# MoE expert phase: storage for the overflow rows' activations across the conditional blocks, and the schedule of weight prefetch into the ring of raw tiles

A Trainium2 kernel in Tile, reviewed for correctness before it was run.

## The reference

~~~python
import math
import jax
import jax.numpy as jnp
from jax import lax
import numpy as np
D_MODEL = 1024
BATCH = 1
SEQ = 256
DEPTH = 2
CHUNK = 64
Q_BLOCK = 128
HEAD_DIM = 64
N_HEADS_SB = 8
N_HEADS_DIFF = 4
N_HEADS_CHUNK = D_MODEL // HEAD_DIM
D_SB = N_HEADS_SB * HEAD_DIM
D_DIFF = N_HEADS_DIFF * 2 * HEAD_DIM
D_MIX = D_SB + D_DIFF
D_IN_EVEN = 3 * D_SB + 3 * D_DIFF
ROPE_THETA = 500000.0
ROT_DIM = HEAD_DIM // 4
LEFT_CHUNKS = 8
BAND = (LEFT_CHUNKS + 1) * CHUNK
REL_CLIP = 128
N_REL = 2 * REL_CLIP + 1
D_FF_DENSE = 2816
N_EXPERTS = 8
TOP_K = 2
D_FF_EXPERT = 3584
RMS_EPS = 1e-6
N_EVEN = (DEPTH + 1) // 2
N_ODD = DEPTH // 2
kernel_name = 'hybrid_stickbreak_diff_chunkband_moe_trunk'
F32 = jnp.float32
def rms_norm(x, g):
    xf = x.astype(F32)
    y = xf * lax.rsqrt(jnp.mean(xf * xf, axis=-1, keepdims=True) + RMS_EPS)
    return (y * g.astype(F32)).astype(x.dtype)
def rope_tables(positions):
    inv_freq = ROPE_THETA ** (-jnp.arange(0, ROT_DIM, 2, dtype=F32) / ROT_DIM)
    ang = positions.astype(F32)[..., None] * inv_freq
    return jnp.cos(ang)[:, None], jnp.sin(ang)[:, None]
def partial_rope(x, cos, sin):
    half = ROT_DIM // 2
    x1 = x[..., :half].astype(F32)
    x2 = x[..., half:ROT_DIM].astype(F32)
    rot = jnp.concatenate([x1 * cos - x2 * sin, x2 * cos + x1 * sin], axis=-1)
    return jnp.concatenate([rot.astype(x.dtype), x[..., ROT_DIM:]], axis=-1)
def split_heads(t, n):
    b, s, _ = t.shape
    return t.reshape(b, s, n, -1).transpose(0, 2, 1, 3)
def merge_heads(o):
    b, h, s, d = o.shape
    return o.transpose(0, 2, 1, 3).reshape(b, s, h * d)
def to_query_blocks(q):
    b, h, s, d = q.shape
    return jnp.moveaxis(q.reshape(b, h, s // Q_BLOCK, Q_BLOCK, d), 2, 0)
def from_query_blocks(o):
    nb, b, h, qb, d = o.shape
    return jnp.moveaxis(o, 0, 2).reshape(b, h, nb * qb, d)
def stick_breaking_attention(q, k, v):
    s_len = q.shape[2]
    nb = s_len // Q_BLOCK
    scale = HEAD_DIM ** -0.5
    k_idx = jnp.arange(s_len)
    def block(args):
        q_blk, start = args
        z = jnp.einsum('bhqd,bhkd->bhqk', q_blk, k, preferred_element_type=F32) * scale
        t_idx = start + jnp.arange(Q_BLOCK)
        past = k_idx[None, :] < t_idx[:, None]
        log_stay = jnp.where(past, jax.nn.log_sigmoid(-z), 0.0)
        between = lax.cumsum(log_stay, axis=3, reverse=True) - log_stay
        w = jnp.where(past, jnp.exp(jax.nn.log_sigmoid(z) + between), 0.0)
        return jnp.einsum('bhqk,bhkd->bhqd', w.astype(v.dtype), v)
    out = lax.map(block, (to_query_blocks(q), jnp.arange(nb, dtype=jnp.int32) * Q_BLOCK))
    return from_query_blocks(out)
def differential_attention(q, k, v, lam):
    b, h, _, s_len, d = q.shape
    nb = s_len // Q_BLOCK
    scale = HEAD_DIM ** -0.5
    k_chunk = jnp.arange(s_len) // CHUNK
    q_blocks = jnp.moveaxis(q.reshape(b, h, 2, nb, Q_BLOCK, d), 3, 0)
    def block(args):
        q_blk, start = args
        sc = jnp.einsum('bhmqd,bhmkd->bhmqk', q_blk, k, preferred_element_type=F32) * scale
        t_chunk = (start + jnp.arange(Q_BLOCK)) // CHUNK
        visible = k_chunk[None, :] <= t_chunk[:, None]
        p = jax.nn.softmax(jnp.where(visible, sc, -jnp.inf), axis=-1)
        w = p[:, :, 0] - lam * p[:, :, 1]
        return jnp.einsum('bhqk,bhkv->bhqv', w.astype(v.dtype), v)
    out = lax.map(block, (q_blocks, jnp.arange(nb, dtype=jnp.int32) * Q_BLOCK))
    return from_query_blocks(out)
def chunk_band_attention(q, k, v, rel_table):
    b, h, s_len, d = q.shape
    nc = s_len // CHUNK
    pad = LEFT_CHUNKS * CHUNK
    scale = HEAD_DIM ** -0.5
    k_pad = jnp.pad(k, ((0, 0), (0, 0), (pad, 0), (0, 0)))
    v_pad = jnp.pad(v, ((0, 0), (0, 0), (pad, 0), (0, 0)))
    i = jnp.arange(CHUNK)
    j = jnp.arange(BAND)
    rel = jnp.clip(pad + i[:, None] - j[None, :], -REL_CLIP, REL_CLIP) + REL_CLIP
    bias = rel_table[:, rel].astype(F32)
    q_chunks = jnp.moveaxis(q.reshape(b, h, nc, CHUNK, d), 2, 0)
    def chunk(args):
        q_c, c = args
        start = c * CHUNK
        k_band = lax.dynamic_slice_in_dim(k_pad, start, BAND, axis=2)
        v_band = lax.dynamic_slice_in_dim(v_pad, start, BAND, axis=2)
        sc = jnp.einsum('bhqd,bhkd->bhqk', q_c, k_band, preferred_element_type=F32) * scale + bias
        valid = (start - pad + j) >= 0
        p = jax.nn.softmax(jnp.where(valid[None, None, None, :], sc, -jnp.inf), axis=-1)
        return jnp.einsum('bhqk,bhkd->bhqd', p.astype(v.dtype), v_band)
    out = lax.map(chunk, (q_chunks, jnp.arange(nc, dtype=jnp.int32)))
    return jnp.moveaxis(out, 0, 2).reshape(b, h, s_len, d)
def even_mixer(h, cos, sin, w_in, q_norm, k_norm, lam_q1, lam_k1, lam_q2, lam_k2, subln, w_out, layer):
    b, s, _ = h.shape
    proj = h @ w_in
    cuts = [D_SB, 2 * D_SB, 3 * D_SB, 3 * D_SB + D_DIFF, 3 * D_SB + 2 * D_DIFF]
    q_sb, k_sb, v_sb, q_df, k_df, v_df = jnp.split(proj, cuts, axis=-1)
    o_sb = stick_breaking_attention(split_heads(q_sb, N_HEADS_SB), split_heads(k_sb, N_HEADS_SB),
                                    split_heads(v_sb, N_HEADS_SB))
    qd = partial_rope(rms_norm(split_heads(q_df, 2 * N_HEADS_DIFF), q_norm), cos, sin)
    kd = partial_rope(rms_norm(split_heads(k_df, 2 * N_HEADS_DIFF), k_norm), cos, sin)
    qd = qd.reshape(b, N_HEADS_DIFF, 2, s, HEAD_DIM)
    kd = kd.reshape(b, N_HEADS_DIFF, 2, s, HEAD_DIM)
    vd = split_heads(v_df, N_HEADS_DIFF)
    lam_init = 0.8 - 0.6 * math.exp(-0.3 * layer)
    lam = (jnp.exp(jnp.sum(lam_q1.astype(F32) * lam_k1.astype(F32)))
           - jnp.exp(jnp.sum(lam_q2.astype(F32) * lam_k2.astype(F32))) + lam_init)
    o_df = rms_norm(differential_attention(qd, kd, vd, lam), subln) * (1.0 - lam_init)
    merged = jnp.concatenate([merge_heads(o_sb), merge_heads(o_df)], axis=-1)
    return merged @ w_out
def odd_mixer(h, w_qkv, q_norm, k_norm, rel_table, w_out):
    q, k, v = jnp.split(h @ w_qkv, 3, axis=-1)
    q = rms_norm(split_heads(q, N_HEADS_CHUNK), q_norm)
    k = rms_norm(split_heads(k, N_HEADS_CHUNK), k_norm)
    o = chunk_band_attention(q, k, split_heads(v, N_HEADS_CHUNK), rel_table)
    return merge_heads(o) @ w_out
def swiglu(h, w_gate, w_up, w_down):
    return (jax.nn.silu(h @ w_gate) * (h @ w_up)) @ w_down
def moe_swiglu(h, w_router, we_gate, we_up, we_down):
    b, s, d = h.shape
    t = h.reshape(b * s, d)
    logits = (t @ w_router).astype(F32)
    top_val, top_idx = lax.top_k(logits, TOP_K)
    gates = jax.nn.softmax(top_val, axis=-1)
    combine = jnp.einsum('tk,tke->te', gates, jax.nn.one_hot(top_idx, N_EXPERTS, dtype=F32))
    y = jnp.zeros_like(t)
    for e in range(N_EXPERTS):
        y = y + combine[:, e:e + 1].astype(t.dtype) * swiglu(t, we_gate[e], we_up[e], we_down[e])
    return y.reshape(b, s, d)
def setup_inputs(seed: int = 0) -> dict:
    key = jax.random.key(seed)
    ks = jax.random.split(key, 32)
    def nrm(k, shape, scale):
        return jax.random.normal(k, shape, F32) * scale
    def gain(k, shape):
        return 1.0 + 0.02 * jax.random.normal(k, shape, F32)
    x = nrm(ks[0], (BATCH, SEQ, D_MODEL), 1.0)
    offsets = jax.random.randint(ks[1], (BATCH, 1), 0, 16, dtype=jnp.int32) * CHUNK
    positions = offsets + jnp.arange(SEQ, dtype=jnp.int32)[None, :]
    return {
        'x': x,
        'positions': positions,
        'ev_attn_norm': gain(ks[2], (N_EVEN, D_MODEL)),
        'ev_w_in': nrm(ks[3], (N_EVEN, D_MODEL, D_IN_EVEN), D_MODEL ** -0.5),
        'ev_q_norm': gain(ks[4], (N_EVEN, HEAD_DIM)),
        'ev_k_norm': gain(ks[5], (N_EVEN, HEAD_DIM)),
        'ev_lambda_q1': nrm(ks[6], (N_EVEN, HEAD_DIM), 0.1),
        'ev_lambda_k1': nrm(ks[7], (N_EVEN, HEAD_DIM), 0.1),
        'ev_lambda_q2': nrm(ks[8], (N_EVEN, HEAD_DIM), 0.1),
        'ev_lambda_k2': nrm(ks[9], (N_EVEN, HEAD_DIM), 0.1),
        'ev_subln': gain(ks[10], (N_EVEN, 2 * HEAD_DIM)),
        'ev_w_out': nrm(ks[11], (N_EVEN, D_MIX, D_MODEL), D_MIX ** -0.5),
        'ev_ffn_norm': gain(ks[12], (N_EVEN, D_MODEL)),
        'ev_w_gate': nrm(ks[13], (N_EVEN, D_MODEL, D_FF_DENSE), D_MODEL ** -0.5),
        'ev_w_up': nrm(ks[14], (N_EVEN, D_MODEL, D_FF_DENSE), D_MODEL ** -0.5),
        'ev_w_down': nrm(ks[15], (N_EVEN, D_FF_DENSE, D_MODEL), D_FF_DENSE ** -0.5),
        'od_attn_norm': gain(ks[16], (N_ODD, D_MODEL)),
        'od_w_qkv': nrm(ks[17], (N_ODD, D_MODEL, 3 * N_HEADS_CHUNK * HEAD_DIM), D_MODEL ** -0.5),
        'od_q_norm': gain(ks[18], (N_ODD, HEAD_DIM)),
        'od_k_norm': gain(ks[19], (N_ODD, HEAD_DIM)),
        'od_rel_bias': nrm(ks[20], (N_ODD, N_HEADS_CHUNK, N_REL), 0.5),
        'od_w_out': nrm(ks[21], (N_ODD, N_HEADS_CHUNK * HEAD_DIM, D_MODEL), (N_HEADS_CHUNK * HEAD_DIM) ** -0.5),
        'od_ffn_norm': gain(ks[22], (N_ODD, D_MODEL)),
        'od_router': nrm(ks[23], (N_ODD, D_MODEL, N_EXPERTS), D_MODEL ** -0.5),
        'od_we_gate': nrm(ks[24], (N_ODD, N_EXPERTS, D_MODEL, D_FF_EXPERT), D_MODEL ** -0.5),
        'od_we_up': nrm(ks[25], (N_ODD, N_EXPERTS, D_MODEL, D_FF_EXPERT), D_MODEL ** -0.5),
        'od_we_down': nrm(ks[26], (N_ODD, N_EXPERTS, D_FF_EXPERT, D_MODEL), D_FF_EXPERT ** -0.5),
    }
def reference(x, positions, ev_attn_norm, ev_w_in, ev_q_norm, ev_k_norm, ev_lambda_q1, ev_lambda_k1,
              ev_lambda_q2, ev_lambda_k2, ev_subln, ev_w_out, ev_ffn_norm, ev_w_gate, ev_w_up, ev_w_down,
              od_attn_norm, od_w_qkv, od_q_norm, od_k_norm, od_rel_bias, od_w_out, od_ffn_norm, od_router,
              od_we_gate, od_we_up, od_we_down):
    cos, sin = rope_tables(positions)
    for layer in range(DEPTH):
        i = layer // 2
        if layer % 2 == 0:
            x = x + even_mixer(rms_norm(x, ev_attn_norm[i]), cos, sin, ev_w_in[i], ev_q_norm[i], ev_k_norm[i],
                               ev_lambda_q1[i], ev_lambda_k1[i], ev_lambda_q2[i], ev_lambda_k2[i],
                               ev_subln[i], ev_w_out[i], layer)
            x = x + swiglu(rms_norm(x, ev_ffn_norm[i]), ev_w_gate[i], ev_w_up[i], ev_w_down[i])
        else:
            x = x + odd_mixer(rms_norm(x, od_attn_norm[i]), od_w_qkv[i], od_q_norm[i], od_k_norm[i],
                              od_rel_bias[i], od_w_out[i])
            x = x + moe_swiglu(rms_norm(x, od_ffn_norm[i]), od_router[i], od_we_gate[i], od_we_up[i],
                               od_we_down[i])
    return x
_drawn_inputs = setup_inputs
def setup_inputs(seed=0):
    import zlib
    import numpy as np
    out = dict(_drawn_inputs(seed))
    spreads = {}
    factors = {'ev_lambda_k2': 3.366,
     'ev_ffn_norm': 3.0,
     'od_attn_norm': 2.9,
     'od_q_norm': 8.0,
     'od_k_norm': 3.564,
     'od_ffn_norm': 7.288}
    for name, (base, spread) in spreads.items():
        noise = np.random.default_rng([zlib.crc32(name.encode()), seed]).standard_normal(out[name].shape)
        drawn = base * np.exp(spread * noise) if base else spread * noise
        out[name] = jnp.asarray(drawn.astype(out[name].dtype))
    for name, factor in factors.items():
        out[name] = (out[name] * factor).astype(out[name].dtype)
    return out
~~~

## The kernel before

This version deadlocked:

~~~text
DeadlockException: Deadlock detected!
Tile ao_4199 (needed by I-4264, InstActivation from kernel.py::777) is waiting for a slot of tag 'ao' (without tag= or offset=, a tile's tag is its name) of pool 'act3' (bufs=1); all of that tag's slots are held by ao_4107.
If the tiles on a line above must be live at the same time, raise bufs= for their tag or give some of them another tag.
  line 1130, in kernel: with _tile.TileContext(nc) as tc:
~~~

Parts that the change does not touch are left out, as marked.

~~~python
import math
from collections import deque
from contextlib import ExitStack, contextmanager
import concourse.bass as bass
import concourse.tile as tile
from concourse import mybir
from concourse._compat import with_exitstack
F32 = mybir.dt.float32
F32R = mybir.dt.float32r
BF = mybir.dt.bfloat16
I32 = mybir.dt.int32
U32 = mybir.dt.uint32
AF = mybir.ActivationFunctionType
OP = mybir.AluOpType
AX = mybir.AxisListType
EngineType = mybir.EngineType
P = 128
D = 1024
S = 256
T = S // P
KB = D // P
HD = 64
N_DF = 4
FFD = 2816
NE = 8
FFE = 3584
EPS = 1e-6
THETA = 500000.0
ROT = 16
NEG = -1.0e38
LAM_INIT = 0.8 - 0.6 * math.exp(-0.3 * 0)
REL_W = 384
SCALE = HD ** -0.5
C_GA0, C_GF0, C_GA1, C_GF1, C_HG, C_DG, C_FREQ, C_RG, C_LAM, C_SUB, C_END = 0, 8, 16, 24, 32, 34, 36, 44, 76, 332, 460
RAW_A, RAW_B, SPLIT = 7, 6, 5
MAIN, OV = 64, 32
GROUPS = P // OV
CAP = MAIN + OV
DYN = True
@with_exitstack
def kernel_body(ctx: ExitStack, tc: tile.TileContext, A: dict, out: bass.AP):
    nc = tc.nc
    consts = ctx.enter_context(tc.tile_pool(name="consts", bufs=1))
    raws = ctx.enter_context(tc.tile_pool(name="raws", bufs=RAW_A))
    wsp = ctx.enter_context(tc.tile_pool(name="wsp", bufs=SPLIT))
    sm = ctx.enter_context(tc.tile_pool(name="sm", bufs=2))
    wide = ctx.enter_context(tc.tile_pool(name="wide", bufs=1))
    psm = ctx.enter_context(tc.tile_pool(name="psm", bufs=2, space=bass.MemoryType.PSUM))
# ... lines 49 to 52 left out
    def bank(tag):
        return psm.tile([P, 512], F32, name=tag)
# ... lines 55 to 59 left out
    def raw_tile():
        pool, tag = ring[0]
        ring.rotate(-1)
        return pool.tile([P, 4, 512], F32, name=tag)
    def split_tile():
        w = wsp.tile([P, 2, 2, 512], F32R, name="w")
        return w[:, 0], w[:, 1]
    def load_cols(segs, pieces=1):
        raw = []
        for k in range(0, KB, 4):
            r = raw_tile()
            s = 4 // pieces
            for i in range(0, 4, s):
                o = 0
# ... lines 74 to 78 left out
        return raw
    def load_rows(w, r0, nr, pieces=1):
        raw = []
        for k in range(0, nr, 2):
            r = raw_tile()
            s = 2 // pieces
            for i in range(0, 2, s):
                nc.sync.dma_start(r[:, 2 * i:2 * i + 2 * s].rearrange("p (f h) c -> p f (h c)", h=2),
# ... lines 87 to 120 left out
    class Feed:
        def __init__(self, loads):
            self.loads, self.raw, self.parts, self.at = iter(loads), [], [], 0
        def fill(self, n):
            while len(self.parts) <= n:
# ... lines 126 to 134 left out
                self.parts.append([(hi[:, i], lo[:, i]) for i in range(2)])
        def take(self, ahead=SPLIT - 1):
            self.fill(self.at + ahead)
            self.at += 1
            return self.parts[self.at - 1]
    @contextmanager
    def in_order():
# ... lines 142 to 148 left out
        for i in traced[start:]:
            if i.engine in (EngineType.PE, EngineType.Activation, EngineType.DVE):
                if i.engine in last:
                    tc.add_manual_dep(i, last[i.engine], mybir.DependencyInfo(
# ... lines 153 to 160 left out
    x = consts.tile([P, T, D], F32, name="x")
    cst = consts.tile([P, C_LAM], F32, name="cst")
    posr = consts.tile([P, T], I32, name="posr")
# ... lines 164 to 180 left out
    wr16 = consts.tile([P, KB, 2 * NE], F32R, name="wr16")
    ident = consts.tile([P, P], F32, name="ident")
# ... lines 183 to 185 left out
    def rstd_of(ss, n, w, scale=1.0, name="ry"):
        a = sm.tile([P, T * 8], F32, name="ra")[:, :w]
        y = sm.tile([P, T * 8], F32, name=name)[:, :w]
        u = sm.tile([P, T * 8], F32, name="ru")[:, :w]
# ... lines 190 to 200 left out
    class Norm:
        def __init__(self, gcol):
            self.hT = [wide.tile([P, KB, S], F32R, name="hT" + s) for s in "hl"]
            self.ss = sm.tile([P, T, 2], F32, name="xss")
            self.gcol = gcol
        def turn(self, kbs):
            for k in kbs[::2]:
                pt = bank("tr").rearrange("p (b s) -> p b s", b=2)
# ... lines 209 to 218 left out
        def squares(self, h, pool, tag, bufs=1):
            for t in range(T):
                sq = pool.tile([P, 512], F32, name="xsq", tag=tag, bufs=bufs)
                nc.scalar.activation(sq, x[:, t, h * 512:h * 512 + 512], AF.Square, accum_out=self.ss[:, t, h:h + 1])
        def rstd(self):
            ss = sm.tile([P, T], F32, name="xs")
# ... lines 225 to 243 left out
    LOW, HIGH = range(0, KB // 2), range(KB // 2, KB)
# ... lines 245 to 254 left out
    def head_start(norm):
        return [(0, LOW), lambda: norm.turn(HIGH), (1, LOW), (0, HIGH), (1, HIGH)]
    def rows_half(acc, h, aT, wb, fs, start, stop):
        for i, (fa, fw) in enumerate(fs):
# ... lines 259 to 266 left out
    def last_rows(acc, aT, wb, nf, norm, junk):
# ... lines 268 to 271 left out
        rows_half(acc, 1, aT, wb, fs[:nf // 2], False, False)
        norm.turn(LOW)
        rows_half(acc, 1, aT, wb, fs[nf // 2:], False, True)
        norm.squares(0, *junk)
        residual(acc, 1)
        return norm
    SEG = ((0, P), (P, S))
    def oT_tiles():
        return [wide.tile([P, KB, S], F32R, name="oT" + s) for s in "hl"]
# ... lines 281 to 283 left out
    with ExitStack() as ph:
        act = ph.enter_context(tc.tile_pool(name="act0", bufs=1, reuse_waits="tile"))
        norm = Norm(C_GA0)
        def consts_late():
            lv = late[:, 0:256].rearrange("p (a d) -> p a d", d=HD)
            lp = act.tile([P, 2, HD], F32, name="lp")
            ls = act.tile([P, 2], F32, name="ls")
# ... lines 291 to 294 left out
            nlam = act.tile([P, 1], F32, name="nlam")
            nc.vector.tensor_tensor(nlam, ls[:, 1:2], ls[:, 0:1], op=OP.subtract)
            nc.vector.tensor_scalar(nlam, nlam, -LAM_INIT, None, op0=OP.add)
            subg = act.tile([P, 2 * HD], F32, name="subg")
# ... lines 299 to 303 left out
        def head_squares(o):
            ss = sm.tile([P, T, 8], F32, name="hss")
            for t in range(T):
                sq = act.tile([P, 512], F32, name="hsq", tag="sq")
# ... lines 308 to 310 left out
        dq = act.tile([P, 2, T, 512], F32, name="dq", tag="n8")
        def diff_prep(o, m, r):
# ... lines 313 to 316 left out
            rp = act.tile([P, 4, T, 8, 8], F32, name="rp", tag="e", bufs=2)
# ... lines 318 to 326 left out
        dqT = act.tile([P, 4, S], F32, name="dqT")
        dkT = act.tile([P, 4, S], F32, name="dkT")
        qT = act.tile([P, 4, S], F32, name="qT")
        kT = act.tile([P, 4, S], F32, name="kT")
        def diff_scores(hh):
# ... lines 332 to 341 left out
            mx = sm.tile([P, 2, T], F32, name="mx", bufs=4)
            sums = sm.tile([P, 2, T], F32, name="sums", bufs=4)
            e = act.tile([P, 2, 384], F32, name="e", bufs=2)
# ... lines 345 to 361 left out
            wT = act.tile([P, 384], F32, name="dwT", tag="w384", bufs=9)
            nc.scalar.activation(wT, pt[:, :384], AF.Copy)
            return wT
        od = act.tile([P, T, 512], F32, name="od", tag="n4")
        oss = act.tile([P, T, N_DF], F32, name="oss")
        def diff_out(hh, wT):
# ... lines 368 to 373 left out
            for t in range(T):
                osq = act.tile([P, P], F32, name="osq", tag="sq")
# ... lines 376 to 383 left out
        def stick_scores(h):
# ... lines 385 to 391 left out
            e = act.tile([P, 384], F32, name="se", bufs=2)
# ... lines 393 to 396 left out
            ee = act.tile([P, 2, 384], F32R, name="see", bufs=2)
# ... lines 398 to 401 left out
            w = act.tile([P, 384], F32, name="sw", tag="w384", bufs=9)
# ... lines 403 to 411 left out
        with in_order():
            wb = Blocks(first)
            warm = act.tile([P, 512], BF, name="warm", tag="sq")
            nc.vector.memset(warm, 0.0)
            for i in range(8):
                mm(bank("za"), warm[:, 0:P], warm, True, True)
            norm.turn(range(0, 2))
            wb.ready(0, 1)
            norm.turn(range(2, 4))
            turned = []
            wb.ready(1)
            one = [range(b, b + 1) for b in range(2)]
            pairs = [range(b, b + 2) for b in range(0, KB, 2)]
            o = products(norm, wb, [
                (0, one[0]), (1, one[0]), (0, one[1]), (1, one[1]), lambda: wb.ready(2), (0, pairs[1]),
                lambda: turned.append(norm.turn(HIGH)), lambda: wb.ready(3), (1, pairs[1]), (0, pairs[2]), (1, pairs[2]),
                (0, pairs[3]), (1, pairs[3])])
            norm.squares(0, act, "sq")
            norm.squares(1, act, "sq")
        cmask = act.tile([P, 64], BF, name="cmask")
        nc.vector.memset(cmask, 0.0)
        nc.vector.memset(cmask[0:64], NEG)
        smask = act.tile([P, P], BF, name="smask")
# ... lines 435 to 437 left out
        part = act.tile([P, 2, P], F32, name="part")
# ... lines 439 to 441 left out
        both = act.tile([P, 2, P], F32R, name="both")
        nc.gpsimd.tensor_copy(both, part)
        suf, negones = both[:, 0], both[:, 1]
        identb = act.tile([P, P], BF, name="identb")
        nc.gpsimd.tensor_copy(identb, ident)
        late = act.tile([P, C_END - C_LAM], F32, name="late")
        nc.sync.dma_start(late, A["small"][:, C_LAM:])
        with tc.issue_after(turned[0]):
            posf = act.tile([P, T], F32, name="posf")
            nc.vector.tensor_copy(posf, posr)
            ang = act.tile([P, T, 8], F32, name="ang")
# ... lines 453 to 457 left out
            for nm, sh in (("cos", 0.25), ("sin", 0.0)):
                kf = act.tile([P, T, 8], F32, name="kf")
                ki = act.tile([P, T, 8], I32, name="ki")
                r = act.tile([P, T, 8], F32, name="rr")
# ... lines 462 to 469 left out
                cs[nm] = act.tile([P, T, 8], F32, name=nm)
                tc.keep_in_program_order(nc.scalar.activation(cs[nm], r, AF.Sin))
        logs = act_set("natural_log_exp_and_others")
        rot = act.tile([P, 2, 4, T, 8], F32, name="rot")
# ... lines 474 to 477 left out
        dg = act.tile([P, 2], F32, name="dg")
# ... lines 479 to 489 left out
        qn = act.tile([P, T, 512], F32, name="qn", tag="n4")
# ... lines 491 to 495 left out
        kn = act.tile([P, T, 512], F32, name="kn", tag="n4")
# ... lines 497 to 502 left out
        vv = act.tile([P, 2, T, 512], F32, name="vv", tag="n8")
# ... lines 504 to 521 left out
    with ExitStack() as ph:
        act = ph.enter_context(tc.tile_pool(name="act1", bufs=1, reuse_waits="tile"))
# ... lines 524 to 526 left out
        def gate_up(c0, n, plan=None):
            a = act.tile([P, T, 512], F32, name="a", bufs=2)
# ... lines 529 to 545 left out
            aT = [act.tile([P, 4, S], F32R, name="aT" + s, bufs=2) for s in "hl"]
# ... lines 547 to 561 left out
    with ExitStack() as ph:
        act = ph.enter_context(tc.tile_pool(name="act2", bufs=1, reuse_waits="tile"))
        hg = act.tile([P, 2], F32, name="hg")
# ... lines 565 to 567 left out
        wr = act.tile([P, KB, NE], F32, name="wr")
        nc.scalar.dma_start(wr, A["router"])
        split_from(wr16[:, :, 0:NE], wr16[:, :, NE:], wr)
        def band_scores(pr, qT, kT, rq):
            hp = pr % 4
            rb = act.tile([P, 2, S], F32, name="rb", bufs=2)
# ... lines 574 to 583 left out
            e = act.tile([P, 2, 384], F32, name="e", bufs=2)
            mx = sm.tile([P, 2, T], F32, name="mx", bufs=4)
            sums = sm.tile([P, 2, T], F32, name="sums", bufs=4)
            eTs = []
            for j in range(2):
# ... lines 589 to 601 left out
                eT = act.tile([P, 384], F32, name="eT", bufs=8)
# ... lines 603 to 614 left out
        QT, KT, RQ, V, E = {}, {}, {}, {}, {}
        def qk(half, plan=None):
            n8 = act.tile([P, 2, T, 512], F32, name="qkn", tag="n8")
            QT[half] = act.tile([P, 4, S], F32, name="qT")
            KT[half] = act.tile([P, 4, S], F32, name="kT")
# ... lines 620 to 630 left out
            nc.vector.tensor_tensor(k4, k4, r.rearrange("p (t h) -> p t h", t=T)[:, :, :, None]
                                    .to_broadcast([P, T, 8, HD]), op=OP.mult)
            def turn():
                trans_keep(n8[:, 1], KT[half], hg[:, 1:2])
            return turn
        def vv(half):
            V[half] = act.tile([P, T, 512], F32, name="v")
# ... lines 638 to 645 left out
        for pr in range(0, 2):
            band_out(pr, E[pr], V[0])
        turn = qk(1)
        for pr in range(2, 4):
            band_out(pr, E[pr], V[0])
        turn()
        scores(range(4, 6))
        vv(1)
# ... lines 654 to 663 left out
    CHUNKS = [(0, 512)] + [(c, 1024) for c in range(512, FFE, 1024)]
# ... lines 665 to 673 left out
    def pieces_of(e):
        for c, (c0, n) in enumerate(CHUNKS):
            for w in (eg[e], eu[e]):
                for k in range(0, KB, 2048 // n):
                    yield cols_piece(w, c0, n, k)
            if c:
                p0, pn = CHUNKS[c - 1]
                for r in range(p0, p0 + pn, 2 * P):
                    yield rows_piece(ed[e], r)
        c0, n = CHUNKS[-1]
        for r in range(c0, c0 + n, 2 * P):
            yield rows_piece(ed[e], r)
    class Pieces:
        def __init__(self, loads, skip=0):
            self.loads, self.tiles = iter(loads), deque()
            for _ in range(skip):
                next(self.loads)
        def more(self, n):
            for _ in range(n):
                load = next(self.loads, None)
                if load:
                    self.tiles.append(load())
        def take(self, n):
            return [self.tiles.popleft() for _ in range(n)]
    class Ordered:
        def begin(self):
            self.bb = nc.cur_bb
            self.before = self.bb.bb.instructions[-1] if self.bb.bb.instructions else None
        def end(self):
            assert nc.cur_bb is self.bb
            traced = self.bb.bb.instructions
            start = next((k + 1 for k in reversed(range(len(traced))) if traced[k] is self.before), 0)
            last = {}
            for i in traced[start:]:
                if i.engine in (EngineType.PE, EngineType.Activation, EngineType.DVE):
                    if i.engine in last:
                        tc.add_manual_dep(i, last[i.engine], mybir.DependencyInfo(
                            mybir.DependencyClass.NoSync, mybir.DependencyReason.DATA), reason="in order")
                    last[i.engine] = i.name
    order = Ordered()
    with ExitStack() as ph:
        act = ph.enter_context(tc.tile_pool(name="act3", bufs=1, reuse_waits="tile"))
        rawb = ph.enter_context(tc.tile_pool(name="rawb", bufs=RAW_B, reuse_waits="tile"))
        iota8 = act.tile([P, 8], F32, name="iota8")
        nc.gpsimd.iota(iota8, pattern=[[1, 8]], base=0, channel_multiplier=0, allow_small_or_imprecise_dtypes=True)
        slots = act.tile([P, 2, P], F32, name="slots")
        nc.gpsimd.iota(slots[:, 0].rearrange("p (g s) -> p g s", g=2), pattern=[[0, 2], [1, MAIN]], base=0,
                       channel_multiplier=0, allow_small_or_imprecise_dtypes=True)
        nc.gpsimd.iota(slots[:, 1].rearrange("p (g s) -> p g s", g=GROUPS), pattern=[[0, GROUPS], [1, OV]], base=MAIN,
                       channel_multiplier=0, allow_small_or_imprecise_dtypes=True)
        slots = slots.rearrange("p a b -> p (a b)")
        both = act.tile([P, 2, P], BF, name="both", tag="disp")
        tri, ones = both[:, 0], both[:, 1]
        nc.gpsimd.memset(tri, 1.0)
        nc.gpsimd.affine_select(tri, tri, pattern=[[1, P]], compare_op=OP.is_gt, fill=0.0, base=0,
                                channel_multiplier=-1)
        nc.gpsimd.memset(ones, 1.0)
        comb = act.tile([P, T, NE], F32, name="comb")
        sel = act.tile([P, T, NE], F32, name="sel")
        selx = act.tile([P, T, NE], F32, name="selx")
        pos = act.tile([P, T, NE], F32, name="pos")
        count = act.tile([P, NE], I32, name="count")
        most = act.tile([P, 1], I32, name="most")
        yx = act.tile([P, T, D], F32, name="yx")
        def dispatch(e):
            dt = act.tile([P, T, 2 * P], F32R, name="disp")
            dx = act.tile([P, T, CAP], F32, name="dispx")
            for t in range(T):
                nc.vector.tensor_scalar(dx[:, t], slots[:, MAIN:MAIN + CAP], pos[:, t, e:e + 1], selx[:, t, e:e + 1],
                                        op0=OP.is_equal, op1=OP.mult)
            for t in range(T):
                nc.vector.tensor_scalar(dt[:, t], slots, pos[:, t, e:e + 1], sel[:, t, e:e + 1],
                                        op0=OP.is_equal, op1=OP.mult)
            return dt.bitcast(F32), dx
        class Rows:
            def __init__(self, e, room):
                self.dt, self.dx = dispatch(e)
                self.xg = room
            def gather(self, kbs):
                o = bank("tr").rearrange("p (b s) -> p b s", b=4)
                for b, kb in enumerate(kbs):
                    for t in range(T):
                        mm(o[:, b, 0:CAP], x[:, t, kb * P:(kb + 1) * P], self.dx[:, t], t == 0, t == T - 1)
                k = kbs[0]
                nc.vector.tensor_tensor(self.xg[:, k:k + 4], o[:, :, 0:CAP],
                                        cst[:, C_GF1 + k:C_GF1 + k + 4, None].to_broadcast([P, 4, CAP]), op=OP.mult)
        def main_cols(o, rows, tiles, n):
            h, kb = n // 2, 0
            for r in tiles:
                for i in range(2048 // n):
                    for k in range(2):
                        mm(o[k * MAIN:(k + 1) * MAIN, 0:h], rows.xg[:, kb, 0:MAIN], r[:, i, k * h:(k + 1) * h],
                           kb == 0, kb == KB - 1)
                    kb += 1
        def over_cols(o, rows, tiles, n):
            h, kb = n // GROUPS, 0
            for r in tiles:
                for i in range(2048 // n):
                    for k in range(GROUPS):
                        mm(o[k * OV:(k + 1) * OV, 0:h], rows.xg[:, kb, MAIN:CAP], r[:, i, k * h:(k + 1) * h],
                           kb == 0, kb == KB - 1)
                    kb += 1
        def swiglu(a, g, u, w):
            nc.scalar.activation(a[:, 0:w], g[:, 0:w], AF.Silu)
            nc.vector.tensor_tensor(a[:, 0:w], u[:, 0:w], a[:, 0:w], op=OP.mult)
        def turn(a, w, dst):
            pt = bank("tr")
            for j in range(w // P):
                nc.tensor.transpose(pt[:, j * P:(j + 1) * P], a[:, j * P:(j + 1) * P], ident)
            nc.scalar.activation(dst[:, 0:w], pt[:, 0:w], AF.Copy)
        def main_down(y, aT, tiles, n, start, stop):
            nb = n // (2 * P)
            for i, r in enumerate(tiles):
                for j in range(2):
                    f = 2 * i + j
                    at = (f % nb) * P + (f // nb) * MAIN
                    for k in range(2):
                        mm(y[k * MAIN:(k + 1) * MAIN], aT[:, at:at + MAIN], r[:, j, k * 512:(k + 1) * 512],
                           start and f == 0, stop and f == n // P - 1)
        def over_down(y, aT, tiles, n, start, stop):
            nb = n // (GROUPS * P)
            blocks = [(f, tiles[f // 2][:, f % 2], (f % nb) * P + (f // nb) * OV) for f in range(n // P)]
            if OV == MAIN:
# ... lines 797 to 800 left out
                return
            for f0 in range(0, n // P, GROUPS):
                for h in range(2):
                    for f, r, at in blocks[f0:f0 + GROUPS]:
                        k = f - f0
                        mm(y[h][k * OV:(k + 1) * OV], aT[:, at:at + OV], r[:, h * 512:(h + 1) * 512],
                           start and f0 == 0, stop and f0 + GROUPS == n // P)
        class Scatter:
            def __init__(self, e, rows):
# ... lines 810 to 818 left out
            def turn(self):
                self.dT = act.tile([P, 2, T, P], F32R, name="dT")
# ... lines 821 to 847 left out
                    for t in range(T):
                        self.halves(1, t, wk[1])
                    return
                for h in range(2):
                    split_from(wk[1][:, 0], wk[1][:, 1], self.yo[h])
                    for t in range(T):
                        o = bank("tr")
                        for i in range(2):
                            mm(o, self.dT[:, 1, t], wk[1][:, i], i == 0, i == 1)
                        self.add_to(t, h, o)
        @contextmanager
        def arm(rv):
            if rv is None:
                yield
                return
            order.end()
            with tc.If(rv > MAIN):
                order.begin()
                yield
                order.end()
            order.begin()
        def expert(e, rows, feed, first, before, rvs):
            s = Scatter(e, rows)
            last = e == NE - 1
            rv = rvs[e] if rvs else None
            nxt = None
            nd = None
            for c, (c0, n) in enumerate(CHUNKS):
                h, ho, m = n // 2, n // GROUPS, n // 256
                a = act.tile([P, 512], F32, name="a", bufs=2)
                done = first and not c
                gt = []
                if not done:
                    gt = feed.take(m)
                    g = bank("mm")
                    main_cols(g, rows, gt, n)
                if c == 1:
                    turn(was, CHUNKS[0][1] // 2, aTs[0][0])
                if c == 2:
                    s.turn()
                if c == 0 and before:
                    before.add(0)
                ut = feed.take(m)
                u = bank("mm")
                main_cols(u, rows, ut, n)
                if done:
                    g = bank("mm")
                    first(g, 0)
                    nc.scalar.activation(a[:, 0:h], g[:, 0:h], AF.Copy)
                    nc.vector.tensor_tensor(a[:, 0:h], u[:, 0:h], a[:, 0:h], op=OP.mult)
                else:
                    swiglu(a, g, u, h)
                if c == 0 and before:
                    before.add(1)
                if c == len(CHUNKS) - 1 and not last:
                    nxt = Rows(e + 1, rooms[(e + 1) % 2])
                with arm(rv):
                    if c == 1:
                        turn(wao, CHUNKS[0][1] // GROUPS, aTs[1][0])
                    ao = act.tile([P, P * 8 // GROUPS * 2], F32, name="ao")
                    go, uo = s.gu
                    if done:
                        first(go, 1)
                    else:
                        over_cols(go, rows, gt, n)
                    over_cols(uo, rows, ut, n)
                    if done:
                        nc.scalar.activation(ao[:, 0:ho], go[:, 0:ho], AF.Copy)
                        nc.vector.tensor_tensor(ao[:, 0:ho], uo[:, 0:ho], ao[:, 0:ho], op=OP.mult)
                    else:
                        swiglu(ao, go, uo, ho)
                feed.more(len(gt) + len(ut))
                if c:
                    pn = CHUNKS[c - 1][1]
                    dn = feed.take(pn // 256)
                    main_down(s.y, aTs[0][(c - 1) % 2], dn, pn, c == 1, False)
                    turn(a, h, aTs[0][c % 2])
                    if nxt:
                        nxt.gather(range(0, 4))
                        nxt.gather(range(4, 8))
                    with arm(rv):
                        over_down(s.yo, aTs[1][(c - 1) % 2], dn, pn, c == 1, False)
                        turn(ao, ho, aTs[1][c % 2])
                    feed.more(len(dn))
                was, wao = a, ao
            n, i = CHUNKS[-1][1], (len(CHUNKS) - 1) % 2
            dn = feed.take(n // 256)
            main_down(s.y, aTs[0][i], dn, n, False, True)
            s.split()
            with arm(rv):
                over_down(s.yo, aTs[1][i], dn, n, False, True)
                s.add_over()
            feed.more(len(dn))
            if last:
                for t in range(T):
                    s.add(t, True)
            return nxt, s
        def experts(rows, feed, first, rvs):
            before = None
            for e in range(NE):
                rows, before = expert(e, rows, feed, first if e == 0 else None, before, rvs)
        def loads():
            yield lambda: load_rows(w_out, 512, 4), 2
            end = [ring.pop() for _ in range(2)]
            ring.extend([(rawb, "rawb")] * RAW_B)
            ring.extend(end)
            yield lambda: load_cols([(eg[0], 0, 512)]), 2
        def pieces():
            for e in range(NE):
                yield from pieces_of(e)
        feed = Feed(loads())
        wk, rooms, aTs = [], [], []
        order.begin()
        aT = four(oT, 1)
        def out_rows(h, f):
            for t in range(T):
                ts = slice(t * P, (t + 1) * P)
                mm3(acc[h][t], (aT[0][:, f, ts], aT[1][:, f, ts]), w2[f][h], False, f == 3)
        w2 = []
        for f in range(4):
            w2.append(feed.take(1))
            out_rows(0, f)
        residual(acc, 0)
        norm = Norm(C_GF1)
        out_rows(1, 0)
        feed.fill(4)
        pieces = Pieces(pieces(), 2)
        pieces.more(RAW_A + RAW_B - 2)
        feed.fill(5)
        out_rows(1, 1)
        norm.turn(LOW)
        feed.fill(6)
        out_rows(1, 2)
        out_rows(1, 3)
        norm.squares(0, act, "a", 2)
        residual(acc, 1)
        feed.fill(7)
        w = wide.tile([P, 2, 2, 512], F32R, name="oTl")
        wk[:] = [w[:, 0], w[:, 1]]
        pz = psm.tile([2 * NE, S], F32, name="zb")
        def logits(kbs):
            for j in range(2):
                for kb in kbs:
                    mm(pz, wr16[:, kb], norm.hT[j][:, kb], kb == 0 and j == 0, kb == KB - 1 and j == 1)
        g = [bank("mm") for _ in range(T)]
        wg = []
        def gate(t, p):
            if len(wg) <= p:
                wg.append(feed.take(0))
            for i in range(2):
                kb = 2 * p + i
                mm3(g[t], norm[t, kb], wg[p][i], kb == 0, kb == KB - 1)
        logits(LOW)
        gate(0, 0)
        norm.turn(HIGH)
        norm.squares(1, act, "a", 2)
        gate(0, 1)
        gate(1, 0)
        logits(HIGH)
        zT = act.tile([P, 512], F32, name="a", bufs=2)[0:2 * NE, 0:S]
        nc.vector.tensor_copy(zT, pz)
        gate(1, 1)
        pl = bank("zb")[:, :T * NE].rearrange("p (t e) -> p t e", t=T)
        for t in range(T):
            for i in range(2):
                mm(pl[:, t], zT[:, t * P:(t + 1) * P], ident[0:2 * NE, i * NE:(i + 1) * NE], i == 0, i == 1)
        gate(0, 2)
        m8 = act.tile([P, T, 8], F32, name="m8")
        i8 = act.tile([P, T, 8], U32, name="i8")
        if8 = act.tile([P, T, 8], F32, name="if8")
        for t in range(T):
            nc.vector.max(out=m8[:, t], in_=pl[:, t])
        for t in range(T):
            nc.vector.max_index(out=i8[:, t], in_max=m8[:, t], in_values=pl[:, t])
        nc.vector.tensor_copy(if8, i8)
        oh = act.tile([P, T, 2, 8], F32, name="oh")
        for t in range(T):
            nc.vector.tensor_tensor(oh[:, t], iota8[:, None, :].to_broadcast([P, 2, 8]),
                                    if8[:, t, 0:2, None].to_broadcast([P, 2, 8]), op=OP.is_equal)
        selb = act.tile([P, T, NE], BF, name="selb")
        nc.vector.tensor_tensor(selb, oh[:, :, 0], oh[:, :, 1], op=OP.add)
        nc.vector.tensor_tensor(sel, oh[:, :, 0], oh[:, :, 1], op=OP.add)
        gt = act.tile([P, T, 4], F32, name="gt")
        nc.vector.tensor_tensor(gt[:, :, 0], m8[:, :, 1], m8[:, :, 0], op=OP.subtract)
        norm.rstd()
        for t in range(T):
            nc.vector.tensor_scalar(selx[:, t], sel[:, t], norm.rx[:, t:t + 1], None, op0=OP.mult)
        pp = bank("zb")[:, :(T + 1) * NE].rearrange("p (t e) -> p t e", t=T + 1)
        mm(pp[:, 0], tri, selb[:, 0], True, True)
        mm(pp[:, 1], tri, selb[:, 1], True, False)
        mm(pp[:, 1], ones, selb[:, 0], False, True)
        mm(pp[:, 2], ones, selb[:, 0], True, False)
        mm(pp[:, 2], ones, selb[:, 1], False, True)
        gate(1, 2)
        gate(0, 3)
        nc.vector.tensor_copy(pos, pp[:, 0:T])
        st = wide.tile([P, 2, 1024], F32, name="oTh")
        rooms.append(st[:, 1, 0:KB * CAP].rearrange("p (k s) -> p k s", s=CAP))
        rows = Rows(0, rooms[0])
        nc.vector.tensor_copy(count, pp[:, T])
        mo = act.tile([P, 1], F32, name="mo")
        nc.vector.tensor_reduce(mo, pp[:, T], axis=AX.X, op=OP.max)
        nc.vector.tensor_copy(most, mo)
        for t in range(T):
            nc.scalar.activation(gt[:, t, 1:2], gt[:, t, 0:1], AF.Exp, scale=norm.rx[:, t:t + 1])
        act_set("silu_and_others")
        sh = st[:, 0].rearrange("p (t c) -> p t c", t=T)
        nc.scalar.activation(sh[:, 0], g[0], AF.Silu, scale=norm.rx[:, 0:1])
        gate(1, 3)
        rows.gather(range(0, 4))
        nc.scalar.activation(sh[:, 1], g[1], AF.Silu, scale=norm.rx[:, 1:2])
        rows.gather(range(4, 8))
        nc.vector.tensor_scalar(gt[:, :, 2:3], gt[:, :, 1:2], 1.0, None, op0=OP.add)
        nc.vector.reciprocal(gt[:, :, 2:3], gt[:, :, 2:3])
        nc.vector.tensor_tensor(gt[:, :, 3:4], gt[:, :, 1:2], gt[:, :, 2:3], op=OP.mult)
        for t in range(T):
            nc.vector.tensor_scalar(comb[:, t], oh[:, t, 0], gt[:, t, 2:3], None, op0=OP.mult)
            nc.vector.scalar_tensor_tensor(comb[:, t], oh[:, t, 1], gt[:, t, 3:4], comb[:, t], op0=OP.mult, op1=OP.add)
        for t in range(T):
            nc.scalar.activation(yx[:, t], x[:, t], AF.Copy)
        st2 = wide.tile([P, 2, 1024], F32, name="hTh")
        rooms.append(st2[:, 0, 0:KB * CAP].rearrange("p (k s) -> p k s", s=CAP))
        aTs[:] = [[st2[:, 1, i * 512:(i + 1) * 512] for i in range(2)], [sh[:, i] for i in range(2)]]
        ring.extend([(wsp, "w")] * SPLIT + [(wide, "hTl")])
        ring.rotate(SPLIT + 1)
        pieces.more(SPLIT + 1 + 2 - 2)
        def first(o, g):
            w, n = (MAIN, 2) if not g else (OV, GROUPS)
            h = 512 // n
            for t in range(T):
                for k in range(n):
                    mm(o[k * w:(k + 1) * w, 0:h], rows0.dt[:, t, g * P:g * P + w], sh[:, t, k * h:(k + 1) * h],
                       t == 0, t == T - 1)
        rows0 = rows
        order.end()
        rvs = None
        if DYN:
            rvs = [nc.values_load(count[0:1, e:e + 1], min_val=0, max_val=S) for e in range(NE)]
        order.begin()
        experts(rows, pieces, first, rvs)
        order.end()
        rv = nc.values_load(most[0:1, 0:1], min_val=0, max_val=S)
        for done in range(CAP, S, CAP):
            with tc.If(rv > done):
                nc.vector.tensor_scalar(pos, pos, -float(CAP), None, op0=OP.add)
                order.begin()
                rows = Rows(0, rooms[0])
                rows.gather(range(0, 4))
                rows.gather(range(4, 8))
                pieces = Pieces(p for e in range(NE) for p in pieces_of(e))
                pieces.more(len(ring))
                experts(rows, pieces, None, None)
                order.end()
_BIG = ("ev_w_in", "ev_w_out", "ev_w_gate", "ev_w_up", "ev_w_down", "od_w_qkv", "od_w_out",
        "od_we_gate", "od_we_up", "od_we_down")
def kernel(**inputs):
    import numpy as np
    import concourse.bacc as _bacc
    import concourse.tile as _tile
    from concourse.bass_utils import run_bass_kernel_spmd as _run
    nc = _bacc.Bacc("TRN2", target_bir_lowering=False, num_devices=1)
    one = {n: np.asarray(a)[0] for n, a in inputs.items()}
    arrays = {n: np.ascontiguousarray(inputs[n]) for n in _BIG}
    arrays["x"] = np.ascontiguousarray(one["x"])
    arrays["positions"] = np.ascontiguousarray(one["positions"].reshape(T, P).T)
    arrays["router"] = np.ascontiguousarray(one["od_router"].reshape(KB, P, NE).transpose(1, 0, 2))
    arrays["rel"] = np.pad(one["od_rel_bias"], ((0, 0), (0, REL_W - one["od_rel_bias"].shape[1])), mode="edge")
    def every(row):
        return np.broadcast_to(row, (P, row.shape[0]))
    freq = np.power(THETA, -np.arange(0, ROT, 2) / ROT).astype(np.float32)
    arrays["small"] = np.ascontiguousarray(np.concatenate(
        [one[n].reshape(KB, P).T for n in ("ev_attn_norm", "ev_ffn_norm", "od_attn_norm", "od_ffn_norm")]
        + [np.tile(one[n], 2)[:, None] for n in ("od_q_norm", "od_k_norm")]
        + [np.tile(np.concatenate([np.ones(ROT, np.float32), one[n][ROT:]]), 2)[:, None]
           for n in ("ev_q_norm", "ev_k_norm")]
        + [every(freq)] + [every(one[n][:ROT]) for n in ("ev_q_norm", "ev_k_norm")]
        + [every(one[n]) for n in ("ev_lambda_q1", "ev_lambda_k1", "ev_lambda_q2", "ev_lambda_k2", "ev_subln")],
        axis=1))
    args = {}
    for n, a in arrays.items():
        args[n] = nc.dram_tensor("in_" + n, a.shape, mybir.dt.from_np(a.dtype), kind="ExternalInput").ap()
    out = nc.dram_tensor("out_0", (S, D), F32, kind="ExternalOutput").ap()
    with _tile.TileContext(nc) as tc:
        kernel_body(tc, args, out)
# ... lines 1132 to 1134 left out
~~~

## The change

The overflow activations of each expert chunk now live in one permanent tile `aos` with two halves chosen by chunk parity. No rotating slot for these activations has to be released from inside a conditional block any more. The two raw tiles that held expert 0's first gate columns are refilled as soon as they have been split, so all 19 ring slots hold weights when the expert loop starts. The arithmetic is meant to stay the same.

~~~diff
--- before.py
+++ after.py
@@ -734,8 +734,9 @@
         pos = act.tile([P, T, NE], F32, name="pos")
         count = act.tile([P, NE], I32, name="count")
         most = act.tile([P, 1], I32, name="most")
         yx = act.tile([P, T, D], F32, name="yx")
+        aos = act.tile([P, 2, 1024 // GROUPS], F32, name="aos")
         def dispatch(e):
             dt = act.tile([P, T, 2 * P], F32R, name="disp")
             dx = act.tile([P, T, CAP], F32, name="dispx")
             for t in range(T):
@@ -902,10 +903,10 @@
                 if c == len(CHUNKS) - 1 and not last:
                     nxt = Rows(e + 1, rooms[(e + 1) % 2])
                 with arm(rv):
                     if c == 1:
-                        turn(wao, CHUNKS[0][1] // GROUPS, aTs[1][0])
-                    ao = act.tile([P, P * 8 // GROUPS * 2], F32, name="ao")
+                        turn(aos[:, 0], CHUNKS[0][1] // GROUPS, aTs[1][0])
+                    ao = aos[:, c % 2]
                     go, uo = s.gu
                     if done:
                         first(go, 1)
                     else:
@@ -928,9 +929,9 @@
                     with arm(rv):
                         over_down(s.yo, aTs[1][(c - 1) % 2], dn, pn, c == 1, False)
                         turn(ao, ho, aTs[1][c % 2])
                     feed.more(len(dn))
-                was, wao = a, ao
+                was = a
             n, i = CHUNKS[-1][1], (len(CHUNKS) - 1) % 2
             dn = feed.take(n // 256)
             main_down(s.y, aTs[0][i], dn, n, False, True)
             s.split()
@@ -981,8 +982,9 @@
         out_rows(1, 3)
         norm.squares(0, act, "a", 2)
         residual(acc, 1)
         feed.fill(7)
+        pieces.more(2)
         w = wide.tile([P, 2, 2, 512], F32R, name="oTl")
         wk[:] = [w[:, 0], w[:, 1]]
         pz = psm.tile([2 * NE, S], F32, name="zb")
         def logits(kbs):
@@ -1069,9 +1071,9 @@
         rooms.append(st2[:, 0, 0:KB * CAP].rearrange("p (k s) -> p k s", s=CAP))
         aTs[:] = [[st2[:, 1, i * 512:(i + 1) * 512] for i in range(2)], [sh[:, i] for i in range(2)]]
         ring.extend([(wsp, "w")] * SPLIT + [(wide, "hTl")])
         ring.rotate(SPLIT + 1)
-        pieces.more(SPLIT + 1 + 2 - 2)
+        pieces.more(SPLIT + 1)
         def first(o, g):
             w, n = (MAIN, 2) if not g else (OV, GROUPS)
             h = 512 // n
             for t in range(T):
~~~

## The check

The check is the build for the chip, then a run in the instruction-level simulator with its race detector on. The run must end, and the outputs must be finite and agree with the reference within bounds. The ways it can end:

A. it passes
B. a data race: two accesses to the same memory (SBUF, PSUM or DRAM) that nothing orders, a PSUM bank conflict among them
C. a semaphore race: a wait that different increments can meet, or an increment or clear that is not ordered with a wait and can change what the wait sees
D. deadlock or hang: instructions wait on each other for ever, whether the build finds the cycle, the simulator stops, or the run times out
E. NaN or inf turns up in an output or on the way
F. wrong values: finite, but they differ from the reference by more than the check allows
G. a read of memory that was never written or still holds another tile's data, or an access out of bounds
H. the build refuses the kernel: no space, an operand or instruction that the hardware rules do not allow, or a check of the builder such as low-precision accumulation
I. the chip stops the program with an error

## The review, before the run

**The reported wait.** The old `ao` had one slot. The chunk-0 tile was written in one `tc.If` and last read by `turn(wao, ...)` in the chunk-1 `tc.If`, where the next `ao` was also first written. A tile that outlives its block cannot be released inside a later block, so the Silu in `swiglu` waited for ever. `aos` is allocated once and never rotated, so this wait is gone.

**Parity of `aos`.** `CHUNKS` has four entries: 512, 1024, 1024, 1024.
- Chunk 0 writes half 0. Chunk 1 reads it with `turn(aos[:, 0], ...)` and then writes half 1.
- Half 1 is turned in chunk 1's second arm. Chunk 2 reuses half 0, chunk 3 reuses half 1, and the next expert starts on half 0.
- Every reader is traced before the next writer of its half, and Tile orders the pair through the tile's access history.

**Shape and space.** `ho = n // GROUPS` is 128 or 256, and each half has `1024 // 4 = 256` columns. The old tile was 512 floats and `aos` is 2×256, so `act3` does not grow.

**Uninitialised reads.** All arms of an expert test the same `rv > MAIN`, so chunk 1 reads half 0 only if chunk 0 wrote it. Copy or Silu fills all 128 partitions and columns `0:ho`, the exact range that is transposed.

**Other tiles that cross an `If`.**
- `s.gu` is last read in chunk 3's first arm and is next needed in the following expert's chunk-0 arm, a different block.
- `s.yo` ends in the `add_over` arm and is next written in the next expert's chunk 1.
- `dT` is rewritten outside any `If` at `c == 2`, after its last uses in `add_over` and `before.add`.
- `tr` banks taken inside an arm are released inside that arm.
- `disp` is rewritten at chunk 3, after `s.turn()` at chunk 2.
- None repeats the `ao` pattern. `Scatter.__init__` is not shown, so the bank count there is inferred: `tr` 2, `mm` 2, and four for `y`, `gu` and `yo`.

**Ring.**
- After the `w_out` and `eg[0]` loads the ring should read 3 raws, 6 rawb, 2 raws (`w_out`), 2 raws (`eg[0]`).
- `pieces.more(RAW_A + RAW_B - 2)` fills 11. The new `pieces.more(2)` lands on the `eg[0]` pair.
- `feed.fill(7)` has already traced the splits that empty that pair. Those splits need `w` slots freed by `out_rows(1, 0..2)`, also traced earlier, so there is no cycle.
- After the extend and rotate, `pieces.more(SPLIT + 1)` fills five `w` and `hTl`, whose old contents end at `gate(1, 3)`. That makes 19 of 19.
- The head is then the three oldest raws, which hold the first pieces consumed. Each later `more(n)` follows the consumption of n pieces, including the overflow reads. First-in, first-out order holds and `take` never runs short.
- Expert 0 takes 2, then 8+2, 8+4, 8+4, 4, which matches `pieces_of` after `skip=2`.

**PSUM.** `over_cols` and `over_down` use four 32-partition outputs. The Trainium skill's "PSUM" page says a starting matmul clears bits per bank and quadrant, so the four groups do not disturb each other. If `go` and `uo` share a bank, `go` has finished before `uo` starts, and its data survives. `yo` starts each quadrant once, for chunk 0, and accumulates afterwards.

**Indices.** In `over_down`, `(f % nb) * P + (f // nb) * OV` matches the layout `turn` makes from four column groups. The four partial sums meet in the scatter's contraction over 128 slots. `slots[:, MAIN:MAIN + CAP]` gives 0..63 then 64..95, as `xg` expects.

**Rerun blocks.** `range(96, 256, 96)` gives two `If`s with `rvs=None`. `aos` is an outer tile there, and the pieces are allocated and consumed inside.

**Numerics.** The matmuls and operand dtypes are unchanged. Empty slots give zero through Silu and the product.

**Least trusted place.** The arms from expert 0's chunk 1 onward deserve the least trust: the earlier build stopped there, so the later blocks and the quadrant path of `add_over` are unproved, and part of `Scatter` is hidden.

A 0.74, B 0.04, C 0.01, D 0.09, E 0.01, F 0.05, G 0.03, H 0.02, I 0.01.

Forecast: A

## The result

The version passed the check. It also gave the right result on a Trainium2 chip.

## Why

**The earlier deadlock.** The message names tag `ao` with one slot: `ao_4107` holds it and `ao_4199` waits. By counting lines, kernel.py::777 is the `Silu` line of `swiglu`.

The holder comes first in code order and the waiter later. One crossing in the old text fits:
- Chunk 0's `ao` was written in chunk 0's arm.
- It was last read by `turn(wao, ...)` at the top of chunk 1's arm.
- Lower in that same arm, the next `ao` was first written, by `Silu`.

In code order that last read precedes the new write, so data dependences alone close no cycle. The likely explanation is that a slot taken before a `tc.If` did not come free inside it. In the main pass, the `ao` tiles of the other chunks had their last read in one arm and their successor's first write in another block.

**Why `aos` removes it.** `aos = act.tile([P, 2, 1024 // GROUPS], ...)` is taken once, so no arm asks for a second slot for these activations. What remains is read and write order on one tile, which Tile tracks. Chunk 0's half is turned before chunk 1 writes, and each later half is turned in its own chunk's second arm. Even a single half would keep the values in order on this reading (not run), so the correctness does not come from the parity.

**A slip that would break it.** Chunk 0 writes `aos[:, 0]`, and chunk 1 turns `aos[:, 0]`. Turning `aos[:, c % 2]` there would read half 1 before chunk 1 writes it. That half is either not written yet or left from an earlier expert (not run). The arms of one expert share `rv > MAIN`, so the reader runs only if the writer ran. The width `CHUNKS[0][1] // GROUPS` is 128, equal to chunk 0's `ho`, so no unwritten column is transposed.

**The prefetch.** The ring holds 7 + 6 + 5 + 1 = 19 slots. The old total before the expert loop was 11 + 6 = 17, because `SPLIT + 1 + 2 - 2` is 6. The new total is 11 + 2 + 6 = 19.

- After 11 pieces the head of the ring is the pair that held `eg[0]`. `feed.fill(7)`, traced before `pieces.more(2)`, has by then traced the splits that read it.
- Eight split tiles pass through five `w` slots, so the last three need `out_rows(1, 0)` to `out_rows(1, 2)`. All three stand earlier.
- After the rotate and `pieces.more(SPLIT + 1)` the head is the oldest raws, which hold the first pieces consumed.

Asking for 21 would have requested slots whose pieces are last read by `over_cols` inside a later `If`, so the request would stand before the reads that free them (not run). In the loop, `feed.more(len(gt) + len(ut))` and `feed.more(len(dn))` stand after the arms that make the last reads, and they ask for as many pieces as were taken, until the pieces run out.

**PSUM.** Overflow outputs start at multiples of 32 partitions and main outputs at multiples of 64. The groups of one output therefore clear bits in separate quadrants, by the Trainium skill's "PSUM" page. The change does not touch this.

**Not settled.** No run isolates the two edits, and none tries `bufs=2` for `ao`. The release rule for conditional blocks is inferred from one failing build and one passing one. Which arms executed, and whether the rerun blocks for counts above 96 ever ran, depends on the routing and is not shown.

## On a chip

A simulator pass alone leaves open real engine and DMA timing, and the state earlier kernels leave in PSUM, whose written-bits persist between kernels by the Trainium skill's "PSUM" page. Here a Trainium2 run also gave the right result, for the inputs it was given. Arms that those inputs did not take stay untested on either, which rests on the `tc.If(rv > MAIN)` and `tc.If(rv > done)` lines in the code.

## The review in hindsight

The forecast was right. The deciding step was "`aos` is allocated once and never rotated, so this wait is gone", followed by the search for any other tile that crosses an `If` in the same way. The ring count of 19 of 19, with the head back at the oldest raws, closed the other half of the change.

One statement was firmer than the evidence. "A tile that outlives its block cannot be released inside a later block" was given as a rule, but it is an inference from the error and the code order. It did not change the outcome. The words "the earlier build stopped there", said of the arms from expert 0's chunk 1 onward, agree with the message. That chunk is the first place where the pattern and `Silu` meet. From `ao_4199` to I-4264 is 65, which is the 64 `over_cols` matmuls and the `Silu` itself, if tiles and instructions share one count.

## What to carry to other kernels

When a tile is written in one conditional block and last read in another, check whether its tag's next tile is first written in that same later block. With one slot, the build here reported a deadlock, and one permanent tile indexed by hand passed. After such a change, check that each half is read at the index where it was written, and that the reader's condition implies the writer's. When a prefetch is deepened, count the ring slots, and confirm that each refill is traced after the last reader of the slot it takes, readers inside conditional blocks included.
